# Gated delta-rule and spatial-gating mixer with MLP and convolution layers

A Trainium2 kernel in raw Bass, and a series of changes to it. Each change is traced through the code, then its result is given.

The kernel streams weight chunks through `raw` on the sync queue, and the scalar and vector queues split each half chunk outside the groups from `G_PW1` to `G_PW2` into a rounded part `whi` and a remainder `wlo`. The tensor queue forms three products per tile from these and from the two planes of `xg` or `hid`, one group of eight halves at a time, into PSUM banks. Mixer and gate work is written as generators whose steps `advance` issues between the pieces of a group, so that each queue interleaves them at numbered quarters. Counting semaphores order the queues: `raw_in`, `hi_ready`, `lo_ready` and `half_free` pace the weight ring, `xg_hi` and `xg_ready` publish the operand tiles, and `banks_free` returns PSUM banks. Several semaphores are preset with `sem_inc` so that the first trips of the loops pass.

## The inputs

The reference program's inputs, by name, type and shape:

~~~text
x: float32 [1, 256, 2048]
e_norm: float32 [1, 2048]
e_w_in: float32 [1, 2048, 6160]
e_conv_w: float32 [1, 4, 3072]
e_a_log: float32 [1, 8]
e_dt_bias: float32 [1, 8]
e_o_norm: float32 [1, 128]
e_ln_g: float32 [1, 1024]
e_ln_b: float32 [1, 1024]
e_w_s: float32 [1, 8, 128, 128]
e_b_s: float32 [1, 8, 128]
e_w_out: float32 [1, 2048, 2048]
o_norm: float32 [1, 2048]
o_pw1: float32 [1, 2048, 4096]
o_pw1_b: float32 [1, 4096]
o_dw: float32 [1, 31, 2048]
o_dw_b: float32 [1, 2048]
o_ln_g: float32 [1, 2048]
o_ln_b: float32 [1, 2048]
o_pw2: float32 [1, 2048, 2048]
o_pw2_b: float32 [1, 2048]
f_norm: float32 [2, 2048]
f_w1: float32 [2, 2048, 8192]
f_w2: float32 [2, 8192, 2048]
final_norm: float32 [2048]
~~~

## The kernel

This version passes the check below. Parts that the changes do not touch are left out, as marked.

~~~python
from contextlib import ExitStack
import concourse.bass as bass
from concourse import mybir
from concourse.alu_op_type import AluOpType as ALU
F32 = mybir.dt.float32
F32R = mybir.dt.float32r
ACT = mybir.ActivationFunctionType
AX = mybir.AxisListType.X
P = 128
D = 2048
T = 256
KT = D // P
TT = T // P
H = 8
HH = 4
C = 64
NQ = 4
NB = 16
WD = 31
CH_K = 4
CH_N = 512
CH = CH_K * CH_N
RAW = 2
HALF = CH // 2
SPLIT = 4
G_QKVZ, G_UV, G_WOUT, G_MLP0, G_PW1, G_PW2, G_MLP1, G_END = 0, 8, 12, 16, 48, 56, 60, 92
NEVER = 1 << 30
GATES_START, BLOCK_START, BLOCK_TIME = 32, 59, 33
AT = {"tok": 0, "gb": 8, "feat": 10, "attn": 12, "t_prod": 14, "levels": 15, "w": 27, "v": 28, "s": 29, "o": 31}
UV_ROWS, UV_MIX = 6, 12
NARROW_BANK = [0, 2] * 6 + [0, 4, 6, 4]
UNSPLIT = G_PW2 - G_PW1
WARM = 12
EPS = 1e-6
ACT_TAPS, BLOCK_TAPS, PIVOT_TILE, PIVOT_AT = 24, 8, 8, 5
BLOCKS = ACT_TAPS // BLOCK_TAPS
RING = 4
DVE_TAPS = WD - ACT_TAPS
PRE = 2 * KT
POOLED = 13
OUT_TILES = [(0, 4), (4, 8), (8, 12), (12, 14), (14, 16)]
MIX_ORDER = [0, 1, 2, 3, 8, 9, 10, 11, 12, 13, 4, 5, 6, 7, 14, 15]
QKVZ_AT = [0, 8, 16, 24, 4, 12, 20, 28]
LEVELS = 6
CONSTS = ["ident", "ones", "upto", "fill", "strict", "lev0t"] + [f"lev{i}" for i in range(1, LEVELS + 1)]
PARAMS, _at = {}, 0
for _n, _w in (("e_norm", KT), ("f_norm0", KT), ("o_norm", KT), ("f_norm1", KT), ("final_norm", KT),
               ("pw1_b", 2 * KT), ("dw_b", KT), ("ln_g", KT), ("ln_b", KT), ("pw2_b", KT),
               ("head_norm", 1), ("a_log", H), ("dt_bias", H), ("eps", 1), ("eps_q", 1)):
    PARAMS[_n] = (_at, _at + _w)
    _at += _w
N_PARAMS = _at
def splits_on(G, k):
    if not isinstance(G, int):
        return True
    half = 8 * G + 11 + k
    return half < 8 * G_PW1 or 8 * G_PW2 <= half < 8 * G_END and G >= G_PW2
def build(nc, xt, wts, pw1, w_ba, consts, params, conv_w, dw, rows, w_s, pw_hi, pw_lo, out):
    with ExitStack() as ctx:
        def sb(name, shape, dt=F32):
            return ctx.enter_context(nc.sbuf_tensor(name, shape, dt))
        def sem(name):
            return ctx.enter_context(nc.semaphore(name))
# ... lines 64 to 78 left out
        def aside(name, at, dt):
            return nc.alloc_sbuf_tensor_at(name, [P, HALF], dt, offset=work_at + 4 * at)
# ... lines 81 to 97 left out
        ps = ctx.enter_context(nc.psum_tensor("ps", [P, 8, 512], F32))
        def const(name):
            return ct[:, CONSTS.index(name), :]
        def param(name):
            a, b = PARAMS[name]
            return pt[:, a:b]
# ... lines 104 to 108 left out
        zwin = work[:, 2 * KT * T:2 * KT * T + 4 * (T + 32)].rearrange("p (n t) -> p n t", t=T + 32)
        def bank(b):
            return ps[:, b, :].rearrange("p (h c) -> p h c", h=HH)
        def per_head(ap):
            return ap.unsqueeze(2).to_broadcast([P, HH, P])
        def all_heads(ap):
            return ap.unsqueeze(1).to_broadcast([P, HH, P])
        pivot = cross[:, 0, :]
        raw_in = [sem(f"raw_in{i}") for i in range(SPLIT)]
        table_in, dw_in = sem("table_in"), sem("dw_in")
        const_in, rows_in = sem("const_in"), sem("rows_in")
        x_again = [sem(f"x_again{j}") for j in range(4)]
        x_in = [sem(f"x_in{j}") for j in range(4)]
        hi_ready, lo_ready = sem("hi_ready"), sem("lo_ready")
        pw_used = sem("pw_used")
        pre_in = [sem(f"pre_in{p}") for p in range(2)]
        pre_hi_out, pre_lo_out = ([sem(f"pre_{n}_out{p}") for p in range(2)] for n in ("hi", "lo"))
        pre_high, pre_low = sem("pre_high"), sem("pre_low")
        pw_hi_in, pw_lo_in = ([sem(f"pw_{n}_in{r}") for r in range(SPLIT)] for n in ("hi", "lo"))
        half_free = sem("half_free")
        cross_ready = sem("cross_ready")
        banks_free = sem("banks_free")
        hid_scaled = sem("hid_scaled")
# ... lines 132 to 166 left out
        def sm(i, n=8):
            return flat_small[:, 16 + 8 * i:16 + 8 * i + n]
        def advance(stream, quarter):
            while stream["next"] <= quarter:
                stream["next"] = next(stream["steps"], NEVER)
        def stream(steps):
            return {"steps": steps, "next": 0}
        def twice(ap):
            return ap.unsqueeze(2).to_broadcast([P, 2, TT, P])
        def tok(m):
            return slice(P * m, P * m + P)
        def woven(tokens):
            return tokens.rearrange("p (h i) -> p i h", h=TT)
        def woven_parts(parts):
            return parts.rearrange("p a (h i) -> p a i h", h=TT)
        def in_order(sums):
            return sums.rearrange("p n (i h) -> p n h i", h=TT)
        def halves(ap):
            return ap.rearrange("p n (h i) -> p n h i", h=TT)
        @block.sync
        def _(sp):
            def load_half(chunk, r, h):
                part = slice(HALF * h, HALF * h + HALF)
                sp.dma_start(raw[:, r, part], wts[chunk][:, part]).then_inc(raw_in[2 * r + h], 16)
            sp.dma_start(pt[:], params).then_inc(const_in, 16)
            sp.sem_inc(pre_low, 1)
            for p in range(2):
                sp.sem_inc(pre_hi_out[p], 16)
                sp.sem_inc(pre_lo_out[p], 16)
            for j in range(4):
                sp.dma_start(x[:, 4 * j:4 * j + 4, :], xt[:, 4 * j:4 * j + 4, :]).then_inc(x_in[j], 16)
                if j < RAW:
                    for h in range(2):
                        load_half(j, j, h)
            def split_chunk(i, r, apart=0):
                for h in range(2):
                    sp.wait_ge(lo_ready, 2 * (RAW * i + r) + h - 2 * RAW + 1 - apart)
                    load_half(RAW * i + r, r, h)
            split_chunk(1, 0)
            for dst, src in ((ct[:], consts), (wba_raw[:], w_ba), (cw[:], conv_w)):
                sp.dma_start(dst, src).then_inc(table_in, 16)
            split_chunk(1, 1)
            sp.dma_start(dwt[:], dw).then_inc(dw_in, 16)
            with sp.Fori(2, 2 * G_PW1) as i:
                for r in range(RAW):
                    split_chunk(i, r)
            split_chunk(2 * G_PW1, 0)
            def pw_load(half, r):
                sp.dma_start(whi[:, r].rearrange("p a b -> p (a b)").bitcast(F32), pw_hi[half]).then_inc(pw_hi_in[r], 16)
                sp.dma_start(wlo[:, r].rearrange("p a b -> p (a b)").bitcast(F32), pw_lo[half]).then_inc(pw_lo_in[r], 16)
            def pw_chunk(g, r):
                sp.wait_ge(pw_used, 3 * g + 3)
                for h in range(2):
                    load_half(4 * G_PW1 + RAW + g, r, h)
            for r in range(SPLIT):
                sp.wait_ge(pre_hi_out[r % 2], 16 * (2 + r // 2))
                sp.wait_ge(pre_lo_out[r % 2], 16 * (2 + r // 2))
                sp.wait_ge(half_free, 8 * G_PW1 + r + 1)
                pw_load(r, r)
                if r == 1:
                    split_chunk(2 * G_PW1, 1)
            for p in range(2):
                sp.wait_ge(pre_hi_out[p], 16 * (PRE // 2 + 1))
                sp.wait_ge(pre_lo_out[p], 16 * (PRE // 2 + 1))
            with sp.Fori(0, KT // 2 - 1) as i:
                for g in range(2):
                    for h in range(2):
                        sp.wait_ge(pw_used, 6 * i + 3 * g + h + 1)
                        pw_load(4 * i + 2 * g + h + SPLIT, 2 * g + h)
                    pw_chunk(2 * i + g, g)
# ... lines 237 to 241 left out
            for n, (a, b) in enumerate(OUT_TILES):
                sp.wait_ge(out_raw, n + 1)
                sp.dma_start(out[:, a:b, :], conv[:, a:b, :]).then_inc(out_done, 16)
            sp.wait_ge(out_done, 16 * len(OUT_TILES))
        @block.gpsimd
        def _(pool):
            for i in range(4):
                if i == 0:
                    pool.wait_ge(s["tok"], 2)
                else:
                    pool.wait_ge(s["gm_out"], i)
                for n, dst in enumerate((ln_g2, ln_b2, b_s2)):
                    pool.dma_start(dst.rearrange("p g c -> p (g c)"),
                                   rows[n:n + 1, 256 * i:256 * i + 256].to_broadcast([P, 256])).then_inc(rows_in, 16)
                pool.dma_start(w_s2.rearrange("p g c -> p (g c)"), w_s[:, 256 * i:256 * i + 256]).then_inc(rows_in, 16)
            pool.wait_ge(s["conv"], 2)
# ... lines 258 to 275 left out
        def _(act):
            side = []
            def copy(dst, src):
                return nc.scalar.activation(dst, src, ACT.Copy)
            def high_part(G, i, skipped=0):
                r = i // 2 % RAW
                act.wait_ge(raw_in[i % SPLIT], 16 * (2 * G - skipped + i // 4 + 1))
                act.wait_ge(half_free, 8 * (G - skipped) + i + 1)
                nc.scalar.activation(whi[:, i % SPLIT].rearrange("p a b -> p (a b)"),
                                     raw[:, r, HALF * (i % 2):HALF * (i % 2) + HALF], ACT.Copy).then_inc(hi_ready, 1)
            def split(G, *ks, skipped=0):
                for k in ks:
                    if splits_on(G, k):
                        high_part(G, 11 + k, skipped)
                    if side:
                        side_work(16 * G + 16 + 2 * k)
            def side_work(quarter):
                for q in range(quarter, quarter + 2):
                    for st in side:
                        advance(st, q)
            def copy_cross(G, par, bias=None, skipped=0):
# ... lines 297 to 301 left out
                if bias is None:
                    copy(cross[:], src).then_inc(cross_ready, 1)
                    return
                for t in range(CH_K):
                    ins = nc.scalar.activation(cross[:, t, :], src[:, t, :], ACT.Identity, bias=bias[:, t:t + 1])
                ins.then_inc(cross_ready, 1)
            def norm_part(e, j, xw, between):
                if 4 <= e < 8:
                    act.wait_ge(banks_free, G_WOUT + e - 4 + 3)
                elif e >= 8:
                    act.wait_ge(x_new, e - 7)
                if e:
                    act.wait_ge(ssum_part, e)
                nc.scalar.activation(padded[:, :, 0:T], xw, ACT.Square).then_inc(sq_ready, 1)
                between()
                if j is not None:
                    act.wait_ge(xg_raw, e + 1)
                    copy(xg[:, 4 * j:4 * j + 4, 0, :], total[:]).then_inc(xg_hi, 1)
            def root(n, at=7):
                act.wait_ge(ms_ready, n + 1)
                nc.scalar.activation(sq_part[:], ps[:, at, 0:T], ACT.Sqrt, scale=1.0 / D, bias=eps).then_inc(root_ready, 1)
            eps, eps_q = param("eps"), param("eps_q")
            gate_bias = param("pw1_b")[:, KT:2 * KT]
            act.wait_ge(const_in, 16)
            for j in range(4):
                act.wait_ge(xg_raw, j + 1)
                copy(xg[:, 4 * j:4 * j + 4, 0, :], total[:]).then_inc(xg_hi, 1)
                for i in range(2 * j, 2 * j + 2):
                    high_part(0, i)
            for j in range(4):
                act.wait_ge(x_in[j], 16)
                if j:
                    act.wait_ge(ssum_part, j)
                nc.scalar.activation(padded[:, :, 0:T], x[:, 4 * j:4 * j + 4, :], ACT.Square).then_inc(sq_ready, 1)
                if j < 3:
                    high_part(0, 8 + j)
            act.wait_ge(table_in, 48)
            copy(wba[:, :, 0, :], wba_raw[:]).then_inc(s["wba_hi"], 1)
            split(0, 0)
            root(0)
# ... lines 342 to 350 left out
            def gate_steps():
# ... lines 352 to 355 left out
                nc.scalar.activation(flat_small[:, 128:130], ps[:, 6, 128:130], ACT.Sqrt, scale=1.0 / D,
                                     bias=eps).then_inc(s["ba_cross"], 1)
                yield GATES_START + 5
                act.wait_ge(s["ba_sum"], 1)
# ... lines 360 to 362 left out
                act.wait_ge(act_step, 1)
                nc.scalar.activation(flat_small[:, 136:144], param("a_log"), ACT.Exp).then_inc(s["softplus"], 1)
                nc.scalar.activation(gates[:, 2], gates[:, 1], ACT.Exp, scale=-1.0).then_inc(act_step, 1)
                yield GATES_START + 9
                act.wait_ge(act_step, 2)
# ... lines 368 to 376 left out
            def mixer_a():
                for b in range(4):
                    hh, m = b // 2, b % 2
                    start = BLOCK_START + BLOCK_TIME * b
                    yield start + AT["tok"]
                    act.wait_ge(s["tok"], b + 1)
                    nc.scalar.activation(buf["sq_k"], bank(4), ACT.Square)
                    nc.scalar.activation(buf["sq_q"], bank(5), ACT.Square).then_inc(s["tok_sq"], 1)
                    yield start + AT["tok"] + 1
                    act.wait_ge(s["ss"], b + 1)
                    nc.scalar.activation(sm(1, 4), sm(0, 4), ACT.Sqrt, bias=eps)
                    nc.scalar.activation(sm(1, 8)[:, 4:8], sm(0, 8)[:, 4:8], ACT.Sqrt, scale=float(P), bias=eps_q).then_inc(s["root"], 1)
                    yield start + AT["gb"]
                    act.wait_ge(s["gb"], b + 1)
                    copy(buf["kbT"], bank(6)).then_inc(s["kb_copy"], 1)
                    act.wait_ge(s["decay_in"], b + 1)
                    nc.scalar.activation(buf["decay"], buf["lg"], ACT.Exp).then_inc(s["decay"], 1)
                    yield start + AT["feat"]
                    act.wait_ge(s["feat"], b + 1)
                    copy(buf["qnT"], bank(4)).then_inc(s["feat_act"], 1)
                    if m:
                        copy(buf["qdT"], bank(5)).then_inc(s["feat_act"], 1)
                    yield start + AT["t_prod"]
                    act.wait_ge(s["t_prod"], b + 1)
                    copy(buf["T"], bank(5)).then_inc(s["t_copy"], 1)
                    for lev in range(1, LEVELS):
                        yield start + AT["levels"] + 2 * lev - 1
                        act.wait_ge(s["ut_prod"], LEVELS * b + lev)
                        copy(ut, ps[:, 4:6, :]).then_inc(s["t_copy"], 1)
                    yield start + AT["levels"] + 2 * LEVELS - 1
                    act.wait_ge(s["ut_prod"], LEVELS * b + LEVELS)
                    copy(buf["U"], bank(4)).then_inc(s["u_copy"], 1)
                    if m:
                        yield start + AT["w"]
                        act.wait_ge(s["w_prod"], hh + 1)
                        nc.scalar.activation(buf["wT"], bank(5), ACT.Copy, scale=-1.0).then_inc(s["w_copy"], 1)
                    yield start + AT["v"]
                    act.wait_ge(s["v_prod"], b + 1)
                    copy(buf["v_new"], bank(6)).then_inc(s["v_copy"], 1)
                    yield start + AT["s"]
                    act.wait_ge(s["s_prod"], b + 1)
                    nc.scalar.activation(buf["o_sq"], bank(4), ACT.Square).then_inc(s["o_sq"], 1)
                    act.wait_ge(s["o_ss"], b + 1)
                    nc.scalar.activation(sm(3, 4), sm(2, 4), ACT.Sqrt, scale=1.0 / P, bias=eps).then_inc(s["o_root"], 1)
                    yield start + AT["o"]
                    act.wait_ge(s["gated"], b + 1)
                    copy(hid[:, 4 * hh:4 * hh + 4, 0, tok(m)], buf["gate_out"]).then_inc(s["mix_hi"], 1)
            def mixer_b():
                for i in range(4):
# ... lines 426 to 429 left out
                    act.wait_ge(s["gv_ss"], i + 1)
                    nc.scalar.activation(sm(6, 4), sm(5, 4), ACT.Sqrt, scale=1.0 / P, bias=eps).then_inc(s["gv_root"], 1)
                    yield start + UV_MIX
                    act.wait_ge(s["gm_out"], i + 1)
                    copy(hid[:, 8 + 2 * i:10 + 2 * i, 0, :], v_act).then_inc(s["gm_hi"], 1)
            side = [stream(mixer_a()), stream(mixer_b())]
            for G in range(3, G_UV):
                qkvz(G)
            for G in range(G_UV, G_WOUT):
# ... lines 439 to 443 left out
                else:
                    act.wait_ge(s["tok"], 2)
                nc.scalar.activation(u_act, total[:, 0:2, :], ACT.Gelu)
                nc.scalar.activation(v_act, total[:, 2:4, :], ACT.Gelu).then_inc(s["uv_ready"], 1)
                split(G, 1, 2, 3, 4, 5, 6, 7)
            def x_piece(j):
                act.dma_start(x[:, 4 * j:4 * j + 4, :], xt[:, 4 * j:4 * j + 4, :]).then_inc(x_again[j], 16)
            act.wait_ge(s["mix_a"], 4)
            x_piece(0)
            for j in range(4):
                G = G_WOUT + j
# ... lines 455 to 460 left out
            def pre_load(n, p):
                act.dma_start(pre_raw[p][:], pw1[n]).then_inc(pre_in[p], 16)
            def pre_store(n, p):
                act.dma_start(pw_hi[n], pre_hi[p][:].bitcast(F32)).then_inc(pre_hi_out[p], 16)
                act.dma_start(pw_lo[n], pre_lo[p][:].bitcast(F32)).then_inc(pre_lo_out[p], 16)
# ... lines 466 to 476 left out
            def mlp(base, layer, q, last, last_norm):
                skipped = UNSPLIT * layer
                for j in range(4):
                    G = base + 8 * q + j
# ... lines 481 to 489 left out
                for j in range(3 if last_norm else 4):
                    G = base + 8 * q + 4 + j
# ... lines 492 to 520 left out
            def window(g, k):
                return zwin[:, g % 4, 2 + k:2 + k + T]
            def gate(g):
                act.wait_ge(s["glu_scaled"], g + 1)
                w = total[:, 2 * (g % 2) + 1, :]
                nc.scalar.activation(w, w, ACT.Sigmoid, bias=gate_bias[:, g:g + 1]).then_inc(s["gate"], 1)
# ... lines 527 to 583 left out
            for j in range(4):
                G = G_PW2 + j
# ... lines 586 to 593 left out
            def gained(t):
                return nc.scalar.activation(conv[:, t, :], x[:, t, :], ACT.Copy, scale=param("final_norm")[:, t:t + 1])
# ... lines 596 to 607 left out
        def _(dve):
# ... lines 609 to 612 left out
            def link(ins):
                chain[0] += 1
                ins.then_inc(dve_step, 1)
                dve.wait_ge(dve_step, chain[0])
            def low_part(G, i, skipped=0):
                dve.wait_ge(hi_ready, 8 * (G - skipped) + i + 1)
                tt(wlo[:, i % SPLIT].rearrange("p a b -> p (a b)"),
                   raw[:, i // 2 % RAW, HALF * (i % 2):HALF * (i % 2) + HALF],
                   whi[:, i % SPLIT].rearrange("p a b -> p (a b)").bitcast(F32), ALU.subtract).then_inc(lo_ready, 1)
            def split(G, *ks, skipped=0):
                for k in ks:
                    if splits_on(G, k):
                        low_part(G, 11 + k, skipped)
                    if side:
                        side_work(16 * G + 16 + 2 * k)
            def side_work(quarter):
                for q in range(quarter, quarter + 2):
                    for st in side:
                        advance(st, q)
            def leave_psum(G, par, skipped=0):
                dve.wait_ge(cross_ready, G - G_MLP0 - skipped + 1)
                tt(halves(total[:]), in_order(ps[:, 4 * par:4 * par + 4, 0:T]), in_order(cross[:]),
                   ALU.add).then_inc(banks_free, 1)
                dve.wait_ge(banks_free, G + 3)
            def products(G):
                dve.wait_ge(half_free, SPLIT + 8 * G + 8)
                return in_order(ps[:, NARROW_BANK[G]:NARROW_BANK[G] + 2, :].rearrange("p b (n t) -> p (b n) t", t=T))
            def by_token(ap, n):
                return ap.unsqueeze(1).to_broadcast([P, n, T])
            def norm_part(e, j, gain, first, G=None, unsplit=False, skipped=0, pre=None):
                xw = x[:, 4 * j:4 * j + 4, :]
                if gain is not None:
                    g = param(gain)[:, 4 * j:4 * j + 4].unsqueeze(2).to_broadcast([P, 4, T])
                    if unsplit:
                        ins = tt(in_order(xf[:, 4 * j:4 * j + 4, :]), halves(xw), halves(g), ALU.mult)
                    else:
                        ins = tt(total[:], xw, g, ALU.mult)
                    ins.then_inc(xg_raw, 1)
                if G is not None:
                    split(G, 2, skipped=skipped)
                dve.wait_ge(sq_ready, e + 1)
                squares = padded[:, :, 0:T].rearrange("p n t -> p t n")
                nc.vector.tensor_reduce(ssum[:] if first else sq_part[:], squares, AX, ALU.add).then_inc(ssum_part, 1)
                dve.wait_ge(ssum_part, e + 1)
                if j == 3:
                    tt(ssum[:], ssum[:], sq_part[:], ALU.add).then_inc(ssum_ready, 1)
                    dve.wait_ge(ssum_ready, e // 4 + 1)
                elif j:
                    link(tt(ssum[:], ssum[:], sq_part[:], ALU.add))
                if G is not None:
                    split(G, 3, skipped=skipped)
                if gain is not None and not unsplit:
                    hi_parts = e + 1 - (2 if e >= 12 else 0)
                    dve.wait_ge(xg_hi, hi_parts)
                    tt(xg[:, 4 * j:4 * j + 4, 1, :], total[:], xg[:, 4 * j:4 * j + 4, 0, :].bitcast(F32),
                       ALU.subtract).then_inc(xg_ready, 1)
                    dve.wait_ge(xg_ready, hi_parts)
                if G is not None:
                    split(G, 4, 5, skipped=skipped)
                    if pre is not None:
                        pre_low_part(*pre)
                    split(G, 6, 7, skipped=skipped)
            def pre_low_part(q, j):
                p, n = j % 2, 8 * q + j
                dve.wait_ge(pre_high, n + 1)
                dve.wait_ge(pre_lo_out[p], 16 * (4 * q + j // 2 + 1))
                tt(pre_lo[p][:], pre_raw[p][:], pre_hi[p][:].bitcast(F32), ALU.subtract).then_inc(pre_low, 1)
            def rms_of(n):
                dve.wait_ge(root_ready, n + 1)
                nc.vector.reciprocal(rms[:], sq_part[:]).then_inc(rms_ready, 1)
                dve.wait_ge(rms_ready, n + 1)
            dve.wait_ge(const_in, 16)
            for j in range(4):
                dve.wait_ge(x_in[j], 16)
                g = param("e_norm")[:, 4 * j:4 * j + 4].unsqueeze(2).to_broadcast([P, 4, T])
                tt(total[:], x[:, 4 * j:4 * j + 4, :], g, ALU.mult).then_inc(xg_raw, 1)
                dve.wait_ge(xg_hi, j + 1)
                tt(xg[:, 4 * j:4 * j + 4, 1, :], total[:], xg[:, 4 * j:4 * j + 4, 0, :].bitcast(F32),
                   ALU.subtract).then_inc(xg_ready, 1)
                dve.wait_ge(xg_ready, j + 1)
                for i in range(2 * j, 2 * j + 2):
                    low_part(0, i)
            for j in range(4):
                norm_part(j, j, None, j == 0)
                if j < 3:
                    low_part(0, 8 + j)
            dve.wait_ge(s["wba_hi"], 1)
            tt(wba[:, :, 1, :], wba_raw[:], wba[:, :, 0, :].bitcast(F32), ALU.subtract).then_inc(s["wba_ready"], 1)
            split(0, 0)
            link(nc.vector.memset(padded[:, :, 0:3], 0.0))
            rms_of(0)
            def qkvz(G):
# ... lines 705 to 711 left out
                if G:
                    dve.wait_ge(s["qkvz_raw"], G - G // 4)
                tt(halves(padded[:, :, 3:3 + T]), products(G), halves(by_token(rms[:], 4)), ALU.mult).then_inc(banks_free, 1)
                dve.wait_ge(banks_free, G + 3)
                for k in range(4):
# ... lines 717 to 729 left out
            def gate_steps():
# ... lines 731 to 750 left out
                tt(gates[:, 4], ps[:, 6, 16:32].rearrange("p (m h) -> p m h", m=TT), gates[:, 2],
                   ALU.subtract).then_inc(s["g"], 1)
            qkvz(0)
            side = [stream(gate_steps())]
            qkvz(1)
            qkvz(2)
            def mixer_a():
                for b in range(4):
# ... lines 759 to 782 left out
                    yield start + AT["gb"]
                    dve.wait_ge(s["gb"], b + 1)
                    link(tt(buf["lg"], bank(4), per_head(gc), ALU.subtract))
                    tt(buf["lg"], buf["lg"], all_heads(const("fill")), ALU.min).then_inc(s["decay_in"], 1)
                    nc.vector.tensor_copy(buf["knT"], bank(5)).then_inc(s["feat_dve"], 1)
                    if m:
                        dve.wait_ge(s["normed"], b + 1)
# ... lines 790 to 792 left out
                    link(tt(buf["decay_s"], buf["decay"], all_heads(const("strict")), ALU.mult))
                    dve.wait_ge(s["feat"], b + 1)
                    link(tt(buf["C"], bank(6), buf["decay_s"], ALU.mult))
                    link(tt(buf["C"], buf["C"], all_heads(const("ident")), ALU.add))
                    tt(buf["U"], buf["C"], all_heads(const("lev0t")), ALU.mult).then_inc(s["inv0"], 1)
                    yield start + AT["attn"]
                    dve.wait_ge(s["attn"], b + 1)
                    tt(buf["attnT"], bank(4), buf["decay"], ALU.mult).then_inc(s["attn_copy"], 1)
                    for lev in range(1, LEVELS + 1):
                        yield start + AT["levels"] + 2 * lev - 2
                        dve.wait_ge(s["y_prod"], LEVELS * b + lev)
                        tt(buf["Z"], bank(6), all_heads(const(f"lev{lev}")), ALU.mult).then_inc(s["z"], 1)
                    yield start + AT["s"]
                    if m == 0:
                        dve.wait_ge(s["s_prod"], b + 1)
                        nc.vector.tensor_copy(buf["state"], bank(5)).then_inc(s["state"], 1)
                    dve.wait_ge(s["o_sq"], b + 1)
                    nc.vector.tensor_reduce(sm(2, 4), buf["o_sq"], AX, ALU.add).then_inc(s["o_ss"], 1)
                    dve.wait_ge(s["o_root"], b + 1)
                    link(nc.vector.reciprocal(sm(7, 4), sm(3, 4)))
                    tt(buf["o_n"], bank(4), per_head(sm(7, 4)), ALU.mult).then_inc(s["o_norm"], 1)
                    yield start + AT["o"]
                    dve.wait_ge(s["o_prod"], b + 1)
# ... lines 816 to 820 left out
                    dst = hid[:, HH * hh:HH * hh + HH, :, tok(m)]
                    tt(dst[:, :, 1, :], buf["gate_out"], dst[:, :, 0, :].bitcast(F32), ALU.subtract).then_inc(s["mix_a"], 1)
                    dve.wait_ge(s["mix_a"], b + 1)
            def mixer_b():
                by_row = lambda ap: ap.unsqueeze(2).to_broadcast([P, 2 * TT, P])
                four = lambda ap: ap.rearrange("p (g m) c -> p g m c", m=TT)
                for i in range(4):
# ... lines 828 to 831 left out
                    link(nc.vector.tensor_scalar(sm(8, 4), sm(8, 4), 1.0 / P, None, ALU.mult))
                    tt(v_rows, bank(7), by_row(sm(8, 4)), ALU.subtract).then_inc(s["gv_center"], 1)
                    yield start + UV_ROWS + 1
                    dve.wait_ge(rows_in, 64 * (i + 1))
# ... lines 836 to 850 left out
                    dst = hid[:, 8 + 2 * i:10 + 2 * i, :, :]
                    tt(dst[:, :, 1, :], v_act, dst[:, :, 0, :].bitcast(F32), ALU.subtract).then_inc(s["mix_b"], 1)
            side = [stream(mixer_a()), stream(mixer_b())]
            for G in range(3, G_UV):
# ... lines 855 to 862 left out
            for j in range(4):
                G = G_WOUT + j
# ... lines 865 to 887 left out
            def mlp(base, layer, q, last, gain):
                skipped = UNSPLIT * layer
                for j in range(4):
                    G = base + 8 * q + j
# ... lines 892 to 907 left out
                for j in range(3 if last and layer else 4):
                    G = base + 8 * q + 4 + j
# ... lines 910 to 918 left out
            def block_of(g, b):
                return prods[:, (BLOCKS * g + b) % RING]
            def add_blocks(g, b):
                dve.wait_ge(s["prods"], BLOCKS * g + b + 1)
                if b > 1:
                    dve.wait_ge(s["blocks"], (BLOCKS - 1) * g + b - 1)
                tt(folds, block_of(g, 0) if b == 1 else folds, block_of(g, b), ALU.add).then_inc(s["blocks"], 1)
# ... lines 926 to 932 left out
            def add_folds(g):
                dve.wait_ge(s["fold"], 3 * g + 3)
                dve.wait_ge(s["taps"], DVE_TAPS * (g + 1))
                tt(conv[:, g, :], conv[:, g, :], folds[:, 0, :], ALU.add).then_inc(s["conv"], 1)
# ... lines 937 to 948 left out
            def gated(g):
                dve.wait_ge(s["gate"], g + 1)
                par = 2 * (g % 2)
                stt(zwin[:, g % 4, 32:32 + T], total[:, par, :], param("pw1_b")[:, g:g + 1], total[:, par + 1, :],
                    ALU.add, ALU.mult).then_inc(s["z_new"], 1)
                dve.wait_ge(s["z_new"], g + 1)
# ... lines 955 to 993 left out
            def center(j):
                w = conv[:, 4 * j:4 * j + 4, :]
                link(tt(w, w, by_token(mean, 4), ALU.subtract))
            def normalize(j):
                w = conv[:, 4 * j:4 * j + 4, :]
                tt(w, w, by_token(rms[:], 4), ALU.mult).then_inc(s["ln_norm"], 1)
            def low_half(j):
                dve.wait_ge(hid_hi, 17 + j)
                tt(hid[:, 4 * j:4 * j + 4, 1, :], conv[:, 4 * j:4 * j + 4, :], hid[:, 4 * j:4 * j + 4, 0, :].bitcast(F32),
                   ALU.subtract).then_inc(hid_ready, 1)
# ... lines 1004 to 1050 left out
        def _(pe):
            mm = nc.tensor.matmul
            def narrow_group(G, operand, ready, order=range(KT)):
                pe.wait_ge(banks_free, G + 1)
                for i in range(8):
                    pe.wait_ge(lo_ready, 8 * G + i + 1)
                    ready(i)
                    r = i % SPLIT
                    for k in range(CH_K // 2):
                        kt = CH_K // 2 * i + k
                        src = order[kt]
                        for n in range(4):
                            cols = slice(P * n, P * n + P)
                            dst = ps[:, NARROW_BANK[G] + n // 2, T * (n % 2):T * (n % 2) + T]
                            mm(dst, whi[:, r, k, cols], woven(operand[:, src, 0, :]), start=(kt == 0 and n % 2 == 0), stop=False,
                               skip_group_check=True)
                            mm(dst, whi[:, r, k, cols], woven(operand[:, src, 1, :]), start=False, stop=False,
                               skip_group_check=True)
                            ins = mm(dst, wlo[:, r, k, cols], woven(operand[:, src, 0, :]), start=False, stop=(kt == KT - 1),
                                     skip_group_check=True)
                        if k == CH_K // 2 - 1:
                            ins.then_inc(half_free, 1)
                        for st in side:
                            advance(st, 16 * G + 2 * i + k)
# ... lines 1075 to 1092 left out
            def last_group(G):
# ... lines 1094 to 1112 left out
                pe.wait_ge(s["last_sq"], 4)
                mm(ps[:, 0, 0:T], const("ones"), padded[:, 3, 0:T], start=False, stop=True).then_inc(ms_ready, 1)
            def pw1_group(g):
                par = 2 * (g % 2)
# ... lines 1117 to 1120 left out
                for i in range(2):
# ... lines 1122 to 1124 left out
                    if g == 0:
                        pe.wait_ge(xg_ready, 9 + i)
                    hi, lo = (w[:, r].rearrange("p a b -> p (a b)") for w in (whi, wlo))
                    for k in range(4):
# ... lines 1129 to 1138 left out
                for k in range(8):
                    kt = 8 + k
                    if g == 0 and k % 4 == 0:
                        pe.wait_ge(xg_raw, 9 + kt // 4)
                    if g == 0 and k == 4:
                        mean_squares(2, G_PW1)
# ... lines 1145 to 1154 left out
            def mean_squares(n, G=None):
                pe.wait_ge(ssum_ready, n + 1)
                if G is not None:
                    pe.wait_ge(banks_free, G + 2)
                mm(ps[:, 7, 0:T], const("ones"), ssum[:], start=True, stop=True).then_inc(ms_ready, 1)
            pe.sem_inc(half_free, SPLIT)
            pe.sem_inc(banks_free, 2)
            side = []
            def xg_tiles(i):
                pe.wait_ge(xg_ready, i // 2 + 1)
            def gate_products():
                yield 19
                mean_squares(0)
                for kt in range(KT):
                    yield 24 + kt // 2
                    if kt == 0:
                        pe.wait_ge(s["wba_ready"], 1)
                    for m in range(TT):
                        mm(ps[:, 6, 64 * m:64 * m + 2 * NB], xg[:, kt, 0, tok(m)],
                           wba[:, kt].rearrange("p a b -> p (a b)"), start=(kt == 0 and m == 0), stop=False,
                           skip_group_check=True)
                        mm(ps[:, 6, 64 * m + NB:64 * m + 2 * NB], xg[:, kt, 1, tok(m)], wba[:, kt, 0, :], start=False,
                           stop=(kt == KT - 1), skip_group_check=True)
            narrow_group(0, xg, xg_tiles)
            side = [stream(gate_products())]
            narrow_group(1, xg, xg_tiles)
            side = []
            for m in range(TT):
                ins = mm(ps[:, 6, 128 + m:129 + m], ssum[:, tok(m)], const("ones")[:, 0:1], start=True, stop=True)
            ins.then_inc(s["ba_prod"], 1)
            def decay_products():
                yield GATES_START + 14
                pe.wait_ge(s["g"], 1)
                mm(ps[:, 6, 0:16], const("upto"), gates[:, 1].rearrange("p m h -> p (m h)"), start=True, stop=True)
                mm(ps[:, 6, 16:32], const("ones"), gates[:, 1].rearrange("p m h -> p (m h)"), start=True,
                   stop=True).then_inc(s["gc_prod"], 1)
            side = [stream(decay_products())]
            narrow_group(2, xg, xg_tiles)
            def transposes(b, src):
                for h in range(HH):
                    ins = nc.tensor.transpose(bank(b)[:, h, :], src(h), const("ident"))
                return ins
            def products(b, left, right):
                for h in range(HH):
                    ins = mm(bank(b)[:, h, :], left[:, h, :], right[:, h, :], start=True, stop=True)
                return ins
            def sums(b, left, right, step):
                for h in range(HH):
                    ins = mm(bank(b)[:, h, :], left[:, h, :], right[:, h, :], start=(step == 0 and h == 0),
                             stop=(step == 1), skip_group_check=True)
                return ins
            def mixer_a():
                for b in range(4):
# ... lines 1208 to 1217 left out
                    transposes(5, lambda h: acts[:, HH * hh + h, tok(m)])
                    transposes(6, lambda h: acts[:, 16 + HH * hh + h, tok(m)]).then_inc(s["tok"], 1)
                    yield start + AT["gb"]
                    pe.wait_ge(s["normed"], b + 1)
                    mm(ps[:, 4, :], const("ones"), buf["lg"].rearrange("p h c -> p (h c)"), start=True, stop=True)
                    transposes(5, lambda h: buf["kn"][:, h, :])
                    transposes(6, lambda h: buf["kb"][:, h, :]).then_inc(s["gb"], 1)
                    yield start + AT["feat"]
                    pe.wait_ge(s["feat_dve"], b + 1)
                    pe.wait_ge(s["kb_copy"], b + 1)
                    transposes(4, lambda h: buf["qn"][:, h, :])
                    if m:
                        transposes(5, lambda h: buf["qd"][:, h, :])
                    products(6, buf["knT"], buf["kbT"]).then_inc(s["feat"], 1)
                    yield start + AT["attn"]
                    pe.wait_ge(s["feat_act"], 3 * hh + 2 * m + 1)
                    products(4, buf["knT"], buf["qnT"]).then_inc(s["attn"], 1)
                    yield start + AT["t_prod"]
                    pe.wait_ge(s["inv0"], b + 1)
                    transposes(5, lambda h: buf["U"][:, h, :]).then_inc(s["t_prod"], 1)
                    for lev in range(1, LEVELS + 1):
                        yield start + AT["levels"] + 2 * lev - 2
                        pe.wait_ge(s["t_copy"], LEVELS * b + lev)
                        products(6, buf["C"], buf["T"]).then_inc(s["y_prod"], 1)
                        yield start + AT["levels"] + 2 * lev - 1
                        pe.wait_ge(s["z"], LEVELS * b + lev)
                        if lev == 1:
                            pe.wait_ge(s["attn_copy"], b + 1)
                        ins = products(4, buf["Z"], buf["U"])
                        if lev < LEVELS:
                            ins = products(5, buf["U"], buf["Z"])
                        ins.then_inc(s["ut_prod"], 1)
                    yield start + AT["w"]
                    pe.wait_ge(s["u_copy"], b + 1)
                    if m:
                        products(5, buf["kd"], buf["U"]).then_inc(s["w_prod"], 1)
                        pe.wait_ge(s["state"], hh + 1)
                        sums(6, buf["U"], buf["vb"], 0)
                        sums(4, buf["qdT"], buf["state"], 0)
                        yield start + AT["v"]
                        pe.wait_ge(s["w_copy"], hh + 1)
                        sums(6, buf["wT"], buf["state"], 1).then_inc(s["v_prod"], 1)
                    else:
                        products(6, buf["U"], buf["vb"]).then_inc(s["v_prod"], 1)
                    yield start + AT["s"]
                    pe.wait_ge(s["v_copy"], b + 1)
# ... lines 1264 to 1270 left out
                    pe.wait_ge(s["o_norm"], b + 1)
                    transposes(6, lambda h: buf["o_n"][:, h, :]).then_inc(s["o_prod"], 1)
            def mixer_b():
                for i in range(4):
# ... lines 1275 to 1323 left out
            def idle_products(n):
                for _ in range(n):
                    mm(ps[:, 4, 0:T], const("ones"), conv[:, 0, :], start=True, stop=True)
# ... lines 1327 to 1336 left out
            def ln_tile(t):
                pe.wait_ge(s["conv"], t + 1)
                mm(ps[:, 0, 0:T], const("ones"), conv[:, t, :], start=False, stop=(t == KT - 1))
                pe.wait_ge(s["ln_sq"], t + 1)
                return mm(ps[:, 1, 0:T], const("ones"), ln_squares[:, t % 4, :], start=False, stop=(t == KT - 1))
# ... lines 1342 to 1358 left out
_INS = ["xt", "wts", "pw1", "w_ba", "consts", "params", "conv_w", "dw", "rows", "w_s"]
# ... lines 1360 to 1371 left out
def kernel(**inputs):
# ... lines 1373 to 1376 left out
    def chunks(w):
        w = w.reshape(4, CH_K, P, -1, CH_N)
        return w.transpose(3, 0, 2, 1, 4).reshape(-1, P, CH)
    def tiles(v):
        return v.reshape(-1, P).T
# ... lines 1382 to 1391 left out
    def mlp(layer):
        for i in range(NQ):
            parts.append(chunks(a["f_w1"][layer][:, i * D:(i + 1) * D]))
            parts.append(chunks(a["f_w2"][layer][i * D:(i + 1) * D]))
# ... lines 1396 to 1424 left out
    args = [nc.dram_tensor(f"in_{n}", arrays[n].shape, F32, kind="ExternalInput").ap() for n in _INS]
    out = nc.dram_tensor("out_t", (P, KT, T), F32, kind="ExternalOutput").ap()
    scratch = [nc.dram_tensor(f"pw_{n}", (PRE, P, HALF), F32, kind="Internal").ap() for n in ("hi", "lo")]
# ... lines 1428 to 1431 left out
~~~

## The check

Each version is built for the chip and then run in the instruction-level simulator with its race detector on. The run must end, and the outputs must be finite and agree with the reference within bounds. A version can fail by a data race (a PSUM bank conflict among them), a semaphore race, a deadlock, NaN or inf, wrong values, a read of memory that it has not written, or a refusal by the build. The simulator fills memory that was never written with NaN and refuses most reads of bytes that still belong to an earlier tile.

## Change 1, to the kernel above

~~~diff
--- before.py
+++ after.py
@@ -188,7 +188,7 @@
             def load_half(chunk, r, h):
                 part = slice(HALF * h, HALF * h + HALF)
                 sp.dma_start(raw[:, r, part], wts[chunk][:, part]).then_inc(raw_in[2 * r + h], 16)
-            sp.dma_start(pt[:], params).then_inc(const_in, 16)
+            load_half(0, 0, 0)
             sp.sem_inc(pre_low, 1)
             for p in range(2):
                 sp.sem_inc(pre_hi_out[p], 16)
~~~

The first statement that the sync queue issues is now load_half(0, 0, 0) instead of the load of params into pt. Two things are to be checked: whether const_in still reaches the 16 that the scalar and vector queues wait for before they read pt, and whether each count of raw_in[0] still stands for the chunk that high_part expects in raw.

The removed line `sp.dma_start(pt[:], params).then_inc(const_in, 16)` carried the printed increment of `const_in`. The scalar and vector queues both stand at a wait for 16 on it before their first use of `pt`. With that source gone both would park there, which is one fault.

The new `load_half(0, 0, 0)` writes `raw[:, 0, 0:1024]` and adds 16 to `raw_in[0]`. Five `sp.sem_inc` calls and one load of `x` follow, none of them a wait. Then the loop reaches j = 0, h = 0 and issues `load_half(0, 0, 0)` again, onto the same bytes and the same semaphore. Being on one queue does not order the writes of two DMAs, and no `sp.wait_ge` stands between them, so the second write to `raw` races the first.

The count is spoiled too: chunk 0 alone brings `raw_in[0]` to 32, the value at which `high_part(0, 4)` expects chunk 2. The race is met first, because sync issues both loads without waiting, whereas the `const_in` fault shows only once the queues have stalled.

Verdict: it fails with a data race.

Result: the version failed with a data race.

~~~text
RaceCondition: Single-core race (core 0)
WRITE(raw) without proper synchronization with prior op WRITE(raw) that updates raw_in0 to 16, but this WRITE only waited on raw_in0 >= 0. Both are SDMA packets (numbered per (queue, engine) ring, over the whole run, in the order their producers registered them): prior is packets on HWDGE queue of SP (qSPDynamicHW) engines 0,1,2,3,4,5,6,7,8,9,10,11,12,13,14,15 (#0 on engine 0); current is packets on HWDGE queue of SP (qSPDynamicHW) engines 0,1,2,3,4,5,6,7,8,9,10,11,12,13,14,15 (#2 on engine 0): same ring (engine 0), but no packet from #0 up to (not including) #2 carries DMB or WB, and a bit on [cut]
[cut]
~~~

## Change 2, to the kernel above

~~~diff
--- before.py
+++ after.py
@@ -31,6 +31,7 @@
 NARROW_BANK = [0, 2] * 6 + [0, 4, 6, 4]
 UNSPLIT = G_PW2 - G_PW1
 WARM = 12
+FIRST_WARM = 8
 EPS = 1e-6
 ACT_TAPS, BLOCK_TAPS, PIVOT_TILE, PIVOT_AT = 24, 8, 8, 5
 BLOCKS = ACT_TAPS // BLOCK_TAPS
@@ -119,6 +120,7 @@
         const_in, rows_in = sem("const_in"), sem("rows_in")
         x_again = [sem(f"x_again{j}") for j in range(4)]
         x_in = [sem(f"x_in{j}") for j in range(4)]
+        x_first, first_hi, first_lo = sem("x_first"), sem("first_hi"), sem("first_lo")
         hi_ready, lo_ready = sem("hi_ready"), sem("lo_ready")
         pw_used = sem("pw_used")
         pre_in = [sem(f"pre_in{p}") for p in range(2)]
@@ -188,16 +190,14 @@
             def load_half(chunk, r, h):
                 part = slice(HALF * h, HALF * h + HALF)
                 sp.dma_start(raw[:, r, part], wts[chunk][:, part]).then_inc(raw_in[2 * r + h], 16)
-            sp.dma_start(pt[:], params).then_inc(const_in, 16)
+            load_half(0, 0, 0)
             sp.sem_inc(pre_low, 1)
             for p in range(2):
                 sp.sem_inc(pre_hi_out[p], 16)
                 sp.sem_inc(pre_lo_out[p], 16)
-            for j in range(4):
-                sp.dma_start(x[:, 4 * j:4 * j + 4, :], xt[:, 4 * j:4 * j + 4, :]).then_inc(x_in[j], 16)
-                if j < RAW:
-                    for h in range(2):
-                        load_half(j, j, h)
+            for j in range(RAW):
+                for h in range(j == 0, 2):
+                    load_half(j, j, h)
             def split_chunk(i, r, apart=0):
                 for h in range(2):
                     sp.wait_ge(lo_ready, 2 * (RAW * i + r) + h - 2 * RAW + 1 - apart)
@@ -322,10 +322,27 @@
                 nc.scalar.activation(sq_part[:], ps[:, at, 0:T], ACT.Sqrt, scale=1.0 / D, bias=eps).then_inc(root_ready, 1)
             eps, eps_q = param("eps"), param("eps_q")
             gate_bias = param("pw1_b")[:, KT:2 * KT]
+            act.dma_start(pt[:], params).then_inc(const_in, 16)
+            act.dma_start(x[:, 0:2, :], xt[:, 0:2, :]).then_inc(x_first, 16)
+            for j in range(4):
+                a = 4 * j if j else 2
+                act.dma_start(x[:, a:4 * j + 4, :], xt[:, a:4 * j + 4, :]).then_inc(x_in[j], 16)
             act.wait_ge(const_in, 16)
-            for j in range(4):
-                act.wait_ge(xg_raw, j + 1)
-                copy(xg[:, 4 * j:4 * j + 4, 0, :], total[:]).then_inc(xg_hi, 1)
+            copy(flat_small[:, 0:1], eps)
+            def first_high(a, b):
+                for t in range(a, b):
+                    ins = nc.scalar.activation(xg[:, t, 0, :], x[:, t, :], ACT.Copy,
+                                               scale=param("e_norm")[:, t:t + 1])
+                return ins
+            act.wait_ge(x_first, 16)
+            first_high(0, 2).then_inc(first_hi, 1)
+            high_part(0, 0)
+            act.wait_ge(x_in[0], 16)
+            first_high(2, 4).then_inc(xg_hi, 1)
+            high_part(0, 1)
+            for j in range(1, 4):
+                act.wait_ge(x_in[j], 16)
+                first_high(4 * j, 4 * j + 4).then_inc(xg_hi, 1)
                 for i in range(2 * j, 2 * j + 2):
                     high_part(0, i)
             for j in range(4):
@@ -682,16 +699,23 @@
                 nc.vector.reciprocal(rms[:], sq_part[:]).then_inc(rms_ready, 1)
                 dve.wait_ge(rms_ready, n + 1)
             dve.wait_ge(const_in, 16)
+            dve.sem_inc(xg_raw, 4)
+            def first_low(a, b):
+                for t in range(a, b):
+                    ins = stt(xg[:, t, 1, :], x[:, t, :], param("e_norm")[:, t:t + 1], xg[:, t, 0, :].bitcast(F32),
+                              ALU.mult, ALU.subtract)
+                return ins
+            dve.wait_ge(x_first, 16)
+            dve.wait_ge(first_hi, 1)
+            first_low(0, 2).then_inc(first_lo, 1)
+            low_part(0, 0)
             for j in range(4):
                 dve.wait_ge(x_in[j], 16)
-                g = param("e_norm")[:, 4 * j:4 * j + 4].unsqueeze(2).to_broadcast([P, 4, T])
-                tt(total[:], x[:, 4 * j:4 * j + 4, :], g, ALU.mult).then_inc(xg_raw, 1)
                 dve.wait_ge(xg_hi, j + 1)
-                tt(xg[:, 4 * j:4 * j + 4, 1, :], total[:], xg[:, 4 * j:4 * j + 4, 0, :].bitcast(F32),
-                   ALU.subtract).then_inc(xg_ready, 1)
-                dve.wait_ge(xg_ready, j + 1)
+                first_low(4 * j if j else 2, 4 * j + 4).then_inc(xg_ready, 1)
                 for i in range(2 * j, 2 * j + 2):
-                    low_part(0, i)
+                    if i:
+                        low_part(0, i)
             for j in range(4):
                 norm_part(j, j, None, j == 0)
                 if j < 3:
@@ -1161,7 +1185,10 @@
             pe.sem_inc(banks_free, 2)
             side = []
             def xg_tiles(i):
-                pe.wait_ge(xg_ready, i // 2 + 1)
+                if i:
+                    pe.wait_ge(xg_ready, i // 2 + 1)
+                else:
+                    pe.wait_ge(first_lo, 1)
             def gate_products():
                 yield 19
                 mean_squares(0)
@@ -1175,9 +1202,12 @@
                            skip_group_check=True)
                         mm(ps[:, 6, 64 * m + NB:64 * m + 2 * NB], xg[:, kt, 1, tok(m)], wba[:, kt, 0, :], start=False,
                            stop=(kt == KT - 1), skip_group_check=True)
+            pe.wait_ge(const_in, 16)
+            for _ in range(FIRST_WARM):
+                mm(ps[:, 4, 0:N_PARAMS], pt[:, 0:P], pt[:], start=True, stop=True)
             narrow_group(0, xg, xg_tiles)
             side = [stream(gate_products())]
-            narrow_group(1, xg, xg_tiles)
+            narrow_group(1, xg, lambda i: pe.wait_ge(xg_ready, i // 2 + 1))
             side = []
             for m in range(TT):
                 ins = mm(ps[:, 6, 128 + m:129 + m], ssum[:, tok(m)], const("ones")[:, 0:1], start=True, stop=True)
~~~

The start is reordered: the scalar queue loads pt and x, xg is formed straight from x with its first two tiles signalled separately, and warm-up matmuls on pt precede the first group. Two things are to be checked: whether first_lo and xg_ready cover every xg tile that narrow_group reads, and whether presetting xg_raw to 4 keeps its later waits matched to their writes.

Half i of `narrow_group(0, xg, xg_tiles)` reads tiles 2i and 2i + 1 in both planes. The scalar queue writes plane 0, and the vector queue waits on `first_hi` or `xg_hi` before it writes plane 1, so a vector signal stands for both. `first_lo` covers tiles 0 and 1; `xg_ready` at 1, 2, 3 and 4 covers tiles 2–3, 4–7, 8–11 and 12–15. Each increment sits on the last tile of its run, and the vector queue is strict FIFO (the Trainium skill, "PSUM — Partial Sum Buffer"). The waits are `first_lo` at i = 0, then `xg_ready` at 1, 2, 2, 3, 3, 4, 4. All sixteen tiles are covered, and group 1 follows on the same queue.

The four start products that raised `xg_raw` are gone, together with the four scalar waits on them; `dve.sem_inc(xg_raw, 4)` supplies the same 4. `norm_part` for e = 0 to 3 has gain `None` and adds nothing. The scalar wait for part e is e + 1, so e = 4 asks for 5: the preset plus that part's own product. `xg_hi` still receives four increments, so `hi_parts` also matches. The warm-up products wait for `const_in` and write bank 4, which neither narrow group 0 nor narrow group 1 writes.

Verdict: it passes the check.

Result: the version passed the check.

## Change 3, on top of change 2

~~~diff
--- before.py
+++ after.py
@@ -1202,12 +1202,9 @@
                            skip_group_check=True)
                         mm(ps[:, 6, 64 * m + NB:64 * m + 2 * NB], xg[:, kt, 1, tok(m)], wba[:, kt, 0, :], start=False,
                            stop=(kt == KT - 1), skip_group_check=True)
-            pe.wait_ge(const_in, 16)
-            for _ in range(FIRST_WARM):
-                mm(ps[:, 4, 0:N_PARAMS], pt[:, 0:P], pt[:], start=True, stop=True)
             narrow_group(0, xg, xg_tiles)
             side = [stream(gate_products())]
-            narrow_group(1, xg, lambda i: pe.wait_ge(xg_ready, i // 2 + 1))
+            narrow_group(1, xg, xg_tiles)
             side = []
             for m in range(TT):
                 ins = mm(ps[:, 6, 128 + m:129 + m], ssum[:, tok(m)], const("ones")[:, 0:1], start=True, stop=True)
~~~

The warm-up matmuls and the tensor queue's const_in wait are removed, and the second narrow_group takes xg_tiles in place of the lambda. Two things are to be checked: whether the first_lo wait at i equal to 0 covers the xg tiles that narrow_group(1, xg, xg_tiles) reads there, and whether no later tensor instruction relies on that const_in wait or on bank 4's earlier contents.

At i = 0 `narrow_group(1, xg, xg_tiles)` reads tiles 0 and 1 of `xg`. `xg_tiles(0)` waits for `first_lo` at 1, which the last instruction of `first_low(0, 2)` raises, and that run writes the low plane of these two tiles behind `first_hi` at 1. For i from 1 to 7 the formula `i // 2 + 1` is the same as the lambda's. The tensor queue has also passed `xg_ready` at 4 in group 0, so every tile is covered.

The removed wait guarded `pt`. Half 0 of group 0 still waits for `first_lo`, and `first_low` stands behind `dve.wait_ge(const_in, 16)` on the vector queue, so the group's matmuls still follow the load of `pt`.

The warm-up products filled columns 0 to 194 of bank 4 (`N_PARAMS` is 195). Reads such as `copy(buf["qnT"], bank(4))` take all 512 columns, which those could not supply. The printed chains in bank 4 open with `start=True`, in `products`, in `sums` at step 0 and in `narrow_group` at kt = 0, so they overwrite and inherit nothing.

Verdict: it passes the check.

Result: the version passed the check.
